# A change to a kernel

A Trainium2 kernel in Tile. Each change is traced through the code before it is run; then its result is given, and at the end why.

## The inputs

From the reference program:

~~~python
D_MODEL = 1024
BATCH = 1
SEQ = 256
DEPTH = 4
N_MIXERS = 3
HEAD_DIM = 64
RMS_EPS = 1e-6
NSA_HEADS = 16
NSA_GROUPS = 4
NSA_REP = NSA_HEADS // NSA_GROUPS
NSA_KV = NSA_GROUPS * HEAD_DIM
CMP_BLOCK = 32
CMP_STRIDE = 16
CMP_HIDDEN = 256
SLC_BLOCK = 64
SLC_TOPK = 16
WINDOW = 512
WIN_QBLOCK = 128
NSA_Q_CHUNK = 64
NSA_IN = NSA_HEADS * HEAD_DIM + 6 * NSA_KV + 3 * NSA_HEADS
NSA_SPLITS = [NSA_HEADS * HEAD_DIM + i * NSA_KV for i in range(7)]
MOBA_HEADS = 16
MOBA_BLOCK = 256
MOBA_TOPK = 3
MOBA_Q_CHUNK = 32
CONV_WIDTH = 3
D_FF = -(-8 * D_MODEL // (3 * 256)) * 256
kernel_name = "hybrid_nsa_moba_shortconv_trunk"
_drawn_inputs = setup_inputs
def setup_inputs(seed: int = 0) -> dict:
    key = jax.random.key(seed)
    ks = jax.random.split(key, 20)
    f32 = jnp.float32
    n_a = (DEPTH + 2) // 3
    n_b = (DEPTH + 1) // 3
    n_c = DEPTH // 3
    def w(k, shape, fan_in):
        return jax.random.normal(k, shape, f32) * (fan_in ** -0.5)
    def gain(k, shape):
        return 1.0 + 0.02 * jax.random.normal(k, shape, f32)
    return {
        "x": jax.random.normal(ks[0], (BATCH, SEQ, D_MODEL), f32),
        "norm_mix": gain(ks[1], (DEPTH, D_MODEL)),
        "norm_ffn": gain(ks[2], (DEPTH, D_MODEL)),
        "norm_final": gain(ks[3], (D_MODEL,)),
        "ffn_w_gate": w(ks[4], (DEPTH, D_MODEL, D_FF), D_MODEL),
        "ffn_w_up": w(ks[5], (DEPTH, D_MODEL, D_FF), D_MODEL),
        "ffn_w_down": w(ks[6], (DEPTH, D_FF, D_MODEL), D_FF),
        "nsa_w_in": w(ks[7], (n_a, D_MODEL, NSA_IN), D_MODEL),
        "nsa_w_out": w(ks[8], (n_a, NSA_HEADS * HEAD_DIM, D_MODEL), NSA_HEADS * HEAD_DIM),
        "nsa_cmp_pos_k": 0.1 * jax.random.normal(ks[9], (n_a, CMP_BLOCK, HEAD_DIM), f32),
        "nsa_cmp_pos_v": 0.1 * jax.random.normal(ks[10], (n_a, CMP_BLOCK, HEAD_DIM), f32),
        "nsa_cmp_k_w1": w(ks[11], (n_a, CMP_BLOCK * HEAD_DIM, CMP_HIDDEN), CMP_BLOCK * HEAD_DIM),
        "nsa_cmp_k_w2": w(ks[12], (n_a, CMP_HIDDEN, HEAD_DIM), CMP_HIDDEN),
        "nsa_cmp_v_w1": w(ks[13], (n_a, CMP_BLOCK * HEAD_DIM, CMP_HIDDEN), CMP_BLOCK * HEAD_DIM),
        "nsa_cmp_v_w2": w(ks[14], (n_a, CMP_HIDDEN, HEAD_DIM), CMP_HIDDEN),
        "moba_w_in": w(ks[15], (n_b, D_MODEL, 3 * MOBA_HEADS * HEAD_DIM), D_MODEL),
        "moba_w_out": w(ks[16], (n_b, MOBA_HEADS * HEAD_DIM, D_MODEL), MOBA_HEADS * HEAD_DIM),
        "conv_w_in": w(ks[17], (n_c, D_MODEL, 3 * D_MODEL), D_MODEL),
        "conv_w": w(ks[18], (n_c, CONV_WIDTH, D_MODEL), CONV_WIDTH),
        "conv_w_out": w(ks[19], (n_c, D_MODEL, D_MODEL), D_MODEL),
    }
def setup_inputs(seed=0):
    import zlib
    import numpy as np
    out = dict(_drawn_inputs(seed))
    spreads = {}
    factors = {'norm_final': 3.001, 'nsa_cmp_pos_k': 6.399}
    for name, (base, spread) in spreads.items():
        noise = np.random.default_rng([zlib.crc32(name.encode()), seed]).standard_normal(out[name].shape)
        drawn = base * np.exp(spread * noise) if base else spread * noise
        out[name] = __import__('jax').numpy.asarray(drawn.astype(out[name].dtype))
    for name, factor in factors.items():
        out[name] = (out[name] * factor).astype(out[name].dtype)
    return out
~~~

## The kernel

This version passes the check below. Parts that the changes do not touch are left out, as marked.

~~~python
from contextlib import ExitStack
import numpy as np
import concourse.bass as bass
import concourse.tile as tile
from concourse import mybir
from concourse.masks import make_identity
F32 = mybir.dt.float32
F32R = mybir.dt.float32r
AF = mybir.ActivationFunctionType
OP = mybir.AluOpType
AX = mybir.AxisListType
PSUM = bass.MemoryType.PSUM
P = 128
D = 1024
S = 256
KT = D // P
NT = S // P
DFF = 2816
FT = DFF // P
DH = 64
EPS = 1e-6
QSCALE = 0.125
NEG = -3.0e38
PART = 8
LAYERS = range(4)
AHEAD = 5
RAW_BUFS = 4
W_BUFS = 5
PR_BUFS = 4
FF_BUFS = 24
ROW_BUFS = 7
PT_BUFS = 5
PS_BUFS = {"A": 4, "B": 3, "C": 1}
NSA_ORDER = ("A K0 q K3 F q F K1 F q F E G K2 q C c0 s D q s T t0 V q s T P q P s T P q T s "
             "c1 s P T t1 s P T s P T P T P").split()
MOBA_ORDER = ("V0 k q k q s k q T s k P q T s k P q T s V1 P T k q s P k T q s P k T q s P T s P O T O O P "
              "O O O O O O O O").split()
OUT_STEPS = [(range(4), range(5)), (range(4), [5]), ([4], range(6)), (range(4), [6]), ([4], [6]), ([5], range(7)),
             (range(4), [7]), ([4], [7]), ([5], [7]), ([6], range(8)), ([7], range(8))]
LO = {"V": "vp", "q": "vp", "nsa_out": "p", "moba_out": "vvvp", "G": "vvp", "K": "vp", "A": "vp", "moba_q": "p", "moba_V": "vp", "moba_k": "vvvp"}
HI = {"q": "aav", "A": "aav", "G": "aav", "K": "av", "nsa_out": "a", "moba_out": "v", "moba_k": "avv", "moba_V": "aav", "moba_q": "avv", "V": "a"}
OUT_BANKS = "AAAB"
CMP_BANK = "B"
GELU = "vector"
CONE = "vector"
NPAIR = 8
NCMP = 15
TANH_C = 0.7978845608028654
class Kernel:
    def __init__(self, ctx, tc, ap):
        self.tc, self.nc, self.ap = tc, tc.nc, ap
        self.const = ctx.enter_context(tc.tile_pool(name="const", bufs=1))
        self.wp = ctx.enter_context(tc.tile_pool(name="wp", bufs=3))
        self.work = ctx.enter_context(tc.tile_pool(name="work", bufs=2))
        self.ps = ctx.enter_context(tc.tile_pool(name="ps", bufs=2, space=PSUM))
        self.pos = 0
# ... lines 57 to 62 left out
    def uid(self, s):
        self.n += 1
        return f"{s}_{self.n}"
    def sb(self, shape, tag, dt=F32, bufs=2):
        return self.work.tile(shape, dt, tag=tag, name=self.uid(tag), bufs=bufs)
    def ff(self, shape, dt=F32R):
        return self.work.tile(shape, dt, tag="ff", name=self.uid("ff"), bufs=FF_BUFS)
    def row(self):
        return self.sb([P, S], "row", bufs=ROW_BUFS)
    def bank(self, tag):
        return self.ps.tile([P, 512], F32, tag=tag, name=self.uid("ps" + tag), bufs=PS_BUFS[tag])
    def load_part(self, q, cut=1):
        t = self.wp.tile([P, PART * P], F32, tag="raw", name=f"raw{q}", bufs=RAW_BUFS)
        n = PART * P // cut
        for i in range(cut):
            self.nc.sync.dma_start(t[:, i * n:(i + 1) * n], self.ap["w"][q, :, i * n:(i + 1) * n])
        self.raw[q] = t
    def split_part(self, q):
        nc = self.nc
        if self.names[q] == "F":
            t = self.wp.tile([P, PART * P], F32, tag="whi", name=f"wf{q}", bufs=W_BUFS)
# ... lines 84 to 86 left out
        if q not in self.raw:
            self.load_part(q)
        src = self.raw.pop(q)
        hi = self.wp.tile([P, PART * P], F32R, tag="whi", name=f"whi{q}", bufs=W_BUFS)
        lo = self.wp.tile([P, PART * P], F32R, tag="wlo", name=f"wlo{q}", bufs=W_BUFS)
        lo_eng, hi_eng = (e.get(self.names[q], d) for e, d in ((LO, "v"), (HI, "a")))
        eng = {"p": nc.gpsimd, "v": nc.vector}[lo_eng[q % len(lo_eng)]]
        copy = {"a": nc.scalar.copy, "v": nc.vector.tensor_copy}[hi_eng[q % len(hi_eng)]]
        n = PART * P // (2 if q < 4 else 1)
        for o in range(0, PART * P, n):
            c = slice(o, o + n)
            copy(hi[:, c], src[:, c])
            eng.tensor_tensor(out=lo[:, c], in0=src[:, c], in1=hi[:, c].bitcast(F32), op=OP.subtract)
        self.parts[q] = (hi, lo)
    def take(self, n=1):
        q, o = divmod(self.pos, PART)
        assert o + n <= PART
        for x in range(q, min(q + AHEAD, self.nblk)):
            if x not in self.parts:
                self.split_part(x)
        self.pos += n
        hi, lo = self.parts[q]
        return hi[:, o * P:(o + n) * P], lo[:, o * P:(o + n) * P]
    def mm3(self, out, wt, act, first, last):
        mm = self.nc.tensor.matmul
        mm(out, wt[0], act[0], start=first, stop=False)
        mm(out, wt[0], act[1], start=False, stop=False)
        mm(out, wt[1], act[0], start=False, stop=last)
    def group_wide(self, outs, acts, ks=range(KT)):
        mm = self.nc.tensor.matmul
        last = (FT if len(acts) == FT else KT) - 1
        todo = [(k, o) for k in ks for o in outs]
        while todo:
            size = min(PART - self.pos % PART, len(todo))
            run = [(k, o, self.take()) for k, o in todo[:size]]
            todo = todo[size:]
            if not todo and self.sums is None:
                self.rms_sums()
            def high(of):
                for k, o, w in of:
                    mm(o, w[0], acts[k].rearrange("p i s -> p (i s)"), start=(k == 0), stop=(k == last))
            high(x for x in run if x[0] < last)
            for k, o, w in run:
                mm(o[:, :S], w[1], acts[k][:, 0, :], start=False, stop=False)
            high(x for x in run if x[0] == last)
    def group(self, outs, acts):
        n = len(acts)
        for k, a in enumerate(acts):
            if k == n - 1 and self.sums is None:
                self.rms_sums()
            for o in outs:
                self.mm3(o, self.take(), (a[:, 0, :], a[:, 1, :]), k == 0, k == n - 1)
    def split(self, dst, src):
        self.nc.scalar.copy(dst[:, 0], src)
        self.nc.vector.tensor_tensor(out=dst[:, 1], in0=src, in1=dst[:, 0].bitcast(F32), op=OP.subtract)
    def prep(self, k, norm):
        nc = self.nc
        h = self.h[k]
        g = self.gain[:, norm, k:k + 1]
        if k == 0:
            self.at = [None] * KT
            self.scaled_rows = []
            self.ssq = None
        if norm < 8:
            a = self.work.tile([P, 2, S], F32R, tag="at", name=self.uid("at"), bufs=8)
# ... lines 152 to 154 left out
        else:
            hg = self.row()
            nc.vector.tensor_scalar(hg, h, g, None, op0=OP.mult)
            self.scaled_rows.append(hg)
        if k == 0:
            self.ssq = self.sb([P, S], "ssq", bufs=1)
            nc.scalar.activation(self.ssq, h, AF.Square)
            return
        sq = self.row()
        nc.scalar.activation(sq, h, AF.Square)
        if k < KT - 1:
            nc.gpsimd.tensor_tensor(out=self.ssq, in0=self.ssq, in1=sq, op=OP.add)
        else:
            self.sq = sq
    def turn_rows(self, k):
        if k == 0:
            self.turned = [[self.bank(c) for _ in range(NT)] for c in "AB"]
        for t in range(NT):
            c = slice(k % 4 * P, (k % 4 + 1) * P)
            self.nc.tensor.transpose(self.turned[k // 4][t][:, c], self.scaled_rows[k][:, t * P:(t + 1) * P],
                                     self.ident)
    def rms_sums(self):
        nc = self.nc
        pt = self.sums = self.bank("C" if self.norm == 8 else "B")
        for t in range(NT):
            c = slice(t * P, (t + 1) * P)
            nc.tensor.matmul(pt[:, t:t + 1], self.ssq[:, c], self.ones, start=True, stop=False)
            nc.tensor.matmul(pt[:, t:t + 1], self.sq[:, c], self.ones, start=False, stop=True)
    def rms_tokens(self):
        nc = self.nc
        v = self.sb([P, NT], "var")
        nc.vector.tensor_scalar(v, self.sums[:, :NT], 1.0 / D, EPS, op0=OP.mult, op1=OP.add)
        self.rstd = self.sb([P, NT], "rstd")
        nc.gpsimd.tensor_tensor(out=self.rstd, in0=v, in1=self.mhalf, op=OP.pow)
    def rms_rows(self):
        nc = self.nc
        pb = self.bank("B")
        for t in range(NT):
            nc.tensor.transpose(pb[:, t * P:(t + 1) * P], self.rstd[:, t:t + 1].to_broadcast([P, P]), self.ident)
        self.rb = self.sb([P, S], "rb", bufs=1)
        nc.vector.tensor_copy(self.rb, pb[:, :S])
    def begin(self, norm):
        self.norm, self.sums, self.rstd, self.rb = norm, None, None, None
        self.late = []
        return self.at
    def project(self, puts, at):
        ps = [self.bank("AABB"[i])[:, :S] for i in range(len(puts))]
        self.group(ps, at)
        self.late += zip(puts, ps)
        if self.rstd is None:
            self.rms_tokens()
            return
        if self.rb is None:
            self.rms_rows()
        for put, p in self.late:
            put(p)
        self.late = []
    def out_step(self, step, acts, norm):
        if step == 0:
            self.outs = {}
        cols, ks = OUT_STEPS[step]
        for m in cols:
            if m not in self.outs:
                self.outs[m] = self.bank("AAAABBAA"[m])
        self.group_wide([self.outs[m] for m in cols], acts, ks)
        if ks[-1] == KT - 1:
            self.put_out([self.outs[m] for m in cols], cols[0], norm)
    def put_out(self, ps, m, norm):
        for i, p in enumerate(ps):
            h = self.h[m + i]
            self.nc.vector.tensor_tensor(out=h, in0=p[:, :S], in1=h, op=OP.add)
            self.nc.vector.tensor_tensor(out=h, in0=p[:, S:], in1=h, op=OP.add)
        for i in range(len(ps)):
            self.prep(m + i, norm)
        if norm == 8:
            for k in range(max(m - 4, 0), m + len(ps) - 4):
                self.turn_rows(k)
    def out_proj(self, acts, norm):
        m = 0
        for n in (4, 1, 1, 1, 1):
            ps = [self.bank(OUT_BANKS[i]) for i in range(n)]
            self.group_wide(ps, acts, range(len(acts)))
            self.put_out(ps, m, norm)
            m += n
    def normed(self, k, norm):
        nc = self.nc
        if k % 2 == 0:
            self.pair = self.sb([P, 2, 2, S], "pt", F32R, bufs=PT_BUFS)
        a, x = self.pair[:, k % 2], self.row()
        nc.vector.scalar_tensor_tensor(x, self.h[k], self.gain[:, norm, k:k + 1], self.rb, op0=OP.mult, op1=OP.mult)
        self.split(a, x)
        return a
    def ffn(self, norm):
        nc = self.nc
        hs, at, final = [], self.begin(norm), []
        def half(dst, p, scale):
            nc.scalar.copy(dst, p[:, S:])
            nc.vector.tensor_tensor(out=dst, in0=p[:, :S], in1=dst, op=OP.add)
            if scale:
                nc.vector.tensor_tensor(out=dst, in0=dst, in1=self.rb, op=OP.mult)
        def act(pg, pu, scale):
            gu = self.sb([P, 2, S], "gu")
            sg, hf = self.row(), self.row()
            half(gu[:, 0, :], pg, scale)
            nc.scalar.activation(sg, gu[:, 0, :], AF.Silu)
            half(gu[:, 1, :], pu, scale)
            nc.vector.tensor_tensor(out=hf, in0=sg, in1=gu[:, 1, :], op=OP.mult)
            h2 = self.ff([P, 2, S])
            self.split(h2, hf)
            hs.append(h2)
        def products(f, a):
            p = [self.bank(c) for c in ("AA", "CB", "AA", "AA", "BB")[f - 2 if f < 4 else 2 + f % 3]]
            for o in p:
                self.group_wide([o], a)
            return p
        ps = [self.bank(c) for c in "AABB"]
        self.group_wide(ps, at)
        self.rms_tokens()
        p = products(2, at)
        self.rms_rows()
        for f in range(2):
# ... lines 276 to 283 left out
        self.out_proj(hs, norm + 1)
    def scaled(self, p):
        f = self.row()
        self.nc.vector.tensor_tensor(out=f, in0=p, in1=self.rb, op=OP.mult)
        return f
    def values(self, at, put):
        ws = [self.take(4) for _ in range(KT)]
        ps = [self.bank("A") for _ in range(NT)]
        mm = self.nc.tensor.matmul
        for k, a in enumerate(at):
            if k == KT - 1 and self.sums is None:
                self.rms_sums()
            for t, p in enumerate(ps):
                s = slice(t * P, (t + 1) * P)
                mm(p, a[:, 0, s], ws[k][0], start=(k == 0), stop=False)
                mm(p, a[:, 0, s], ws[k][1], start=False, stop=False)
                mm(p, a[:, 1, s], ws[k][0], start=False, stop=(k == KT - 1))
        if self.rstd is None:
            self.rms_tokens()
        for t, p in enumerate(ps):
            put(t, p)
    def softmax(self, cols, gates):
        nc = self.nc
        pr = self.sb([P, 3 * S], "pr", bufs=PR_BUFS)
        mn = self.sb([P, 4], "mn", bufs=3)
        den = self.sb([P, 4], "den", bufs=3)
        rc = self.sb([P, 4], "rc", bufs=3)
        for j, (src, c) in enumerate(cols):
            n = c.stop - c.start
            nc.vector.tensor_tensor_reduce(pr[:, c], src, self.mask[:, S - n:], -QSCALE, 3.0e38, OP.add, OP.min,
                                           mn[:, j:j + 1])
        for j, (src, c) in enumerate(cols):
            nc.scalar.activation(pr[:, c], pr[:, c], AF.Exp, bias=mn[:, j:j + 1],
                                 scale=-1.0, accum_out=den[:, j:j + 1])
        nc.vector.reciprocal(rc, den)
        for j, (src, c) in enumerate(cols):
            nc.gpsimd.tensor_scalar(pr[:, c], pr[:, c], rc[:, j:j + 1], gates[j], op0=OP.mult, op1=OP.mult)
        return pr
    def steps(self, order, does):
        n = {}
        for step in order:
            k = step[0]
            n[k] = int(step[1:]) if step[1:] else n.get(k, -1) + 1
            does[k](n[k])
    def put_keys(self, dst, p):
        nc = self.nc
        f = self.scaled(p)
        for i in range(2):
            r = slice(i * DH, (i + 1) * DH)
            nc.scalar.copy(dst[r, 0, i, :], f[r])
            nc.vector.tensor_tensor(out=dst[r, 1, i, :], in0=f[r], in1=dst[r, 0, i, :].bitcast(F32), op=OP.subtract)
    def pad_keys(self):
        for kt in self.keys:
            for a in range(2):
                self.nc.gpsimd.memset(kt[(1 - a) * DH:(2 - a) * DH, :, a, :].bitcast(F32), 0.0)
    def moba(self, norm):
        nc, at = self.nc, self.begin(norm)
        mm = nc.tensor.matmul
        v = [[], []]
        def put_values(t, p):
            r = self.rstd[:, t:t + 1]
            for c in range(2):
                x = self.ff([P, 2, S])
                src = p[:, c * S:(c + 1) * S]
                nc.scalar.activation(x[:, 0, :], src, AF.Identity, scale=r)
                nc.vector.scalar_tensor_tensor(x[:, 1, :], src, r, x[:, 0, :].bitcast(F32), op0=OP.mult,
                                               op1=OP.subtract)
                v[t].append(x)
        qs, outs, prs, pend = [], [], [], []
        def project_k(p):
            self.project([lambda x: self.put_keys(self.keys[p % 4], x)], at)
        def project_q(p):
            q = self.ff([P, 2, S])
            self.project([lambda x: self.split(q, self.scaled(x))], at)
            qs.append(q)
        def scores(p):
            q, kt = qs[p], self.keys[p % 4]
            s = []
            for t in range(NT):
                n = (t + 1) * P
                o = self.bank("A")[:, :2 * n].rearrange("p (a s) -> p a s", a=2)
                c = slice(t * P, (t + 1) * P)
                mm(o, q[:, 0, c], kt[:, 0, :, :n], start=True, stop=False)
                mm(o, q[:, 1, c], kt[:, 0, :, :n], start=False, stop=False)
                mm(o, q[:, 0, c], kt[:, 1, :, :n], start=False, stop=True)
                s.append(o)
            cols = [(s[t][:, i], slice((t + i) * S if t else i * P, (t + i + 1) * S if t else (i + 1) * P))
                    for t in range(NT) for i in range(2)]
            prs.append(self.softmax(cols, [1.0] * 4))
        def turn(p):
            pr = prs[p]
            b0, b1 = self.bank("B"), self.bank("B")
# ... lines 376 to 380 left out
            t0 = self.sb([P, 2, 512], "pt", F32R, bufs=PT_BUFS)
            t1 = self.sb([P, 2, S], "pt", F32R, bufs=PT_BUFS)
            self.split(t0, b0)
            self.split(t1, b1[:, :S])
            pend.append((t0, t1))
        def weigh(p):
            t0, t1 = pend[p]
            o = self.bank("C")
# ... lines 389 to 394 left out
            for i in range(2):
                r = slice(i * DH, (i + 1) * DH)
                src = o[r, i * S:(i + 1) * S]
                nc.scalar.copy(d[r, 0, :], src)
                nc.vector.tensor_tensor(out=d[r, 1, :], in0=src, in1=d[r, 0, :].bitcast(F32), op=OP.subtract)
            outs.append(d)
        self.steps(MOBA_ORDER, {"V": lambda _: self.values(at, put_values), "k": project_k, "q": project_q,
                                "s": scores, "T": turn, "P": weigh, "O": lambda n: self.out_step(n, outs, norm + 1)})
    def nsa(self, j, norm):
        nc, at = self.nc, self.begin(norm)
        mm = nc.tensor.matmul
        w2 = self.sb([P, 2, 2, P], "w2", bufs=1)
        nc.sync.dma_start(w2, self.ap["w2"][j])
        pos = self.sb([P, 2, 16], "pos", bufs=1)
        nc.sync.dma_start(pos, self.ap["cpos"][j])
        xs = [self.sb([P, 656], "pt", bufs=PT_BUFS) for _ in range(2)]
        for a in range(2):
            nc.gpsimd.memset(xs[a][:, 512:], 0.0)
            x = xs[a][:, 512:640].rearrange("p (r c) -> p r c", c=16)
            for i in range(2):
                nc.vector.tensor_copy(x[:, :, i], pos[:, a, 8 * i:8 * i + 8])
        def put_raw(a, gp):
            def put(p):
                f = self.scaled(p)
                for i in range(2):
                    src = f[i * DH:(i + 1) * DH].rearrange("p (c r i) -> p i r c", i=2, r=8)
                    o = (2 * gp + i) * P
                    dst = xs[a][:, o:o + P].rearrange("p (r c) -> p r c", c=16)
                    nc.vector.tensor_copy(dst[:DH], src[:, 0])
                    nc.scalar.copy(dst[DH:], src[:, 1])
            return put
        def project_raw(_):
            self.project([put_raw(a, gp) for a in range(2) for gp in range(2)], at)
        def put_keys(b, gp):
            def put(p):
                f = self.scaled(p)
                for i in range(2):
                    kk = self.keys[2 * gp + i]
                    r, o = slice(i * DH, (i + 1) * DH), slice((1 - i) * DH, (2 - i) * DH)
                    nc.scalar.copy(kk[r, 0, b, :], f[r])
                    nc.scalar.copy(kk[o, 0, b, :], f[r])
                    for eng, d in ((nc.vector, r), (nc.gpsimd, o)):
                        eng.tensor_tensor(out=kk[d, 1, b, :], in0=f[r], in1=kk[r, 0, b, :].bitcast(F32),
                                          op=OP.subtract)
            return put
        gates = self.sb([P, NT, 48], "gates", bufs=1)
        def put_gates(p):
            f = self.scaled(p)
            pg = self.bank("B")
            for t in range(NT):
                nc.tensor.transpose(pg[:, t * P:(t + 1) * P], f[:, t * P:(t + 1) * P], self.ident)
            nc.scalar.activation(gates, pg[:, :S].rearrange("p (t c) -> p t c", t=NT)[:, :, 80:], AF.Exp, scale=-1.0)
            nc.vector.tensor_scalar(gates, gates, 1.0, None, op0=OP.add)
            nc.vector.reciprocal(gates, gates)
        qs = []
        def project_q(_):
            q = self.ff([P, 2, S])
            def put(p):
                f = self.scaled(p)
                for i in range(2):
                    r, o = slice(i * DH, (i + 1) * DH), slice((1 - i) * DH, (2 - i) * DH)
                    nc.scalar.copy(q[r, i, :], f[r])
                    nc.vector.tensor_tensor(out=q[o, i, :], in0=f[r], in1=q[r, i, :].bitcast(F32), op=OP.subtract)
            self.project([put], at)
            qs.append(q)
        hidden, vc, zk = [], [], self.zk
        pc = []
        def compress(n):
            if n == 0:
                pc.append(self.bank("B")[:, :320].rearrange("p (n c) -> p n c", n=4))
            for jj in range(4 * n, 4 * n + 4):
                w = self.take(4)[0]
                for i in range(4):
                    a, hf = divmod(i, 2)
                    x = xs[a]
                    src = bass.AP(tensor=x.tensor, offset=x.offset + jj % 8 * 16 + jj // 8,
                                  ap=[list(x.ap[0]), [P, 5], [1, 16]])
                    mm(pc[0][:, 2 * hf + a], w[:, i * P:(i + 1) * P], src, start=(jj == 0 and i == 0),
                       stop=(jj == 15), skip_group_check=True)
# ... lines 474 to 488 left out
        def compress_keys(_):
            gt = hidden[0]
            pk = self.bank("B")
            for i in range(2):
                mm(pk[:, :DH], w2[:, 0, i, :], gt[:, i, :DH], start=(i == 0), stop=(i == 1))
            src = pk[:, :DH].rearrange("p (g c) -> p g c", g=4)
            nc.scalar.copy(zk[:, :, 112:128], src)
            nc.vector.tensor_tensor(out=zk[:, :, 240:256], in0=src, in1=zk[:, :, 112:128].bitcast(F32), op=OP.subtract)
        def compress_values(_):
# ... lines 498 to 512 left out
            for g in range(4):
                x, o = vc[g], g * P
                for r in range(4):
                    rows = slice(r * 32, (r + 1) * 32)
                    nc.scalar.copy(x[rows, r, :DH], pv[rows, o:o + DH])
                    nc.vector.tensor_tensor(out=x[rows, r, DH:], in0=pv[rows, o + DH:o + P],
                                            in1=x[rows, r, :DH].bitcast(F32), op=OP.subtract)
        ptc = self.sb([P, 4, S], "ptc", F32R, bufs=1)
        phs = []
        def compressed(gp):
            p = self.bank(CMP_BANK)
            for i in range(8):
                q = qs[4 * gp + i // 2][:, i % 2, :]
                for n, c in enumerate((112, 240)):
                    mm(p[:, :S], zk[:, 2 * gp + i // 4, c - 16 * i:c - 16 * i + P], q, start=(i == 0 and n == 0),
                       stop=(i == 7 and n == 1))
            sc = self.row()
            nc.scalar.copy(sc, p[:, :S])
            pq = self.bank(CMP_BANK)
            for t in range(NT):
                nc.tensor.transpose(pq[:, t * P:(t + 1) * P], sc[:, t * P:(t + 1) * P], self.ident)
            pc = self.row()
            p3 = pc.rearrange("p (h c) -> p h c", c=16)
            nc.vector.tensor_tensor(out=pc, in0=pq[:, :S], in1=self.cneg, op=OP.add)
            mx = self.sb([P, 16], "cmx")
            bc = mx[:, :, None].to_broadcast([P, 16, 16])
            nc.vector.tensor_reduce(out=mx, in_=p3, op=OP.max, axis=AX.X)
            nc.vector.tensor_tensor(out=p3, in0=p3, in1=bc, op=OP.subtract)
            nc.scalar.activation(pc, pc, AF.Exp, scale=QSCALE)
            getattr(nc, CONE).tensor_tensor(out=pc, in0=pc, in1=self.cone, op=OP.mult)
            nc.vector.tensor_reduce(out=mx, in_=p3, op=OP.add, axis=AX.X)
            nc.vector.tensor_scalar(mx, mx, 1e-30, None, op0=OP.max)
            nc.vector.reciprocal(mx, mx)
            m2 = mx.rearrange("p (t h) -> p t h", t=NT)
            nc.vector.tensor_tensor(out=m2, in0=m2, in1=gates[:, :, 8 * gp:8 * gp + 8], op=OP.mult)
            nc.vector.tensor_tensor(out=p3, in0=p3, in1=bc, op=OP.mult)
            ph = self.sb([P, 16, 2, 16], "ph", F32R, bufs=1)
            nc.scalar.copy(ph[:, :, 0, :], p3)
            nc.vector.tensor_tensor(out=ph[:, :, 1, :], in0=p3, in1=ph[:, :, 0, :].bitcast(F32), op=OP.subtract)
            phs.append(ph)
        def turn_compressed(gp):
            ph = phs[gp]
            pf = ph.bitcast(F32).rearrange("p (t g r) i c -> p t g (r i c)", t=NT, g=2)
            pt = self.bank(CMP_BANK)
            for g in range(2):
                for t in range(NT):
                    nc.tensor.transpose(pt[:, g * S + t * P:g * S + (t + 1) * P], pf[:, t, g, :], self.ident)
            nc.scalar.copy(ptc[:, 2 * gp:2 * gp + 2, :], pt.rearrange("p (g s) -> p g s", g=2))
        v = [[], []]
        def put_values(t, p):
            r = self.rstd[:, t:t + 1]
            for b in range(2):
                v[t].append([])
                for gp in range(2):
                    x = self.ff([P, 2, 3, DH])
                    o = b * S + gp * P
                    src = p[:, o:o + P].rearrange("p (g d) -> p g d", g=2)
                    nc.scalar.activation(x[:, :, 0::2, :], src[:, :, None, :].to_broadcast([P, 2, 2, DH]),
                                         AF.Identity, scale=r)
                    nc.vector.scalar_tensor_tensor(x[:, :, 1, :], src, r, x[:, :, 0, :].bitcast(F32), op0=OP.mult,
                                                   op1=OP.subtract)
                    v[t][b].append(x.rearrange("p g i d -> p g (i d)"))
        def scores(p):
            kk = self.keys[p // 2]
            s0 = self.bank("A").rearrange("p (i b s) -> p i b s", i=2, b=2)
            s1 = [self.bank("A").rearrange("p (b s) -> p b s", b=2) for _ in range(2)]
            for i in range(2):
                for n in range(2):
                    mm(s0[:, i], qs[p][:, i, :P], kk[:, n, :, :P], start=(n == 0), stop=(n == 1))
            for i in range(2):
                for n in range(2):
                    mm(s1[i], qs[p][:, i, P:], kk[:, n], start=(n == 0), stop=(n == 1))
            prs.append([])
            for i in range(2):
                cols = [(s0[:, i, b], slice(b * P, (b + 1) * P)) for b in range(2)]
                cols += [(s1[i][:, b], slice((1 + b) * S, (2 + b) * S)) for b in range(2)]
                h = 2 * p + i
                g = [gates[:, t, 16 * (b + 1) + h:16 * (b + 1) + h + 1] for t in range(2) for b in range(2)]
                prs[p].append(self.softmax(cols, g))
        prs, pend, outs = [], [], []
        def turn(p):
            b0, b1 = [self.bank("B") for _ in range(2)], self.bank("B")
            for i, pr in enumerate(prs[p]):
# ... lines 596 to 602 left out
                x = self.sb([P, 2, 512], "pt", F32R, bufs=PT_BUFS)
                self.split(x, b0[b])
                t0.append(x)
            t1 = self.sb([P, 2, 512], "pt", F32R, bufs=PT_BUFS)
            self.split(t1, b1)
            pend.append((t0, t1))
        def weigh(p):
            g, (t0, t1) = p // 2, pend[p]
            o = self.bank("C")
# ... lines 612 to 628 left out
            d = self.ff([P, 2, S])
            self.split(d, f)
            outs.append(d)
        def project_keys(i):
            self.project([put_keys(i // 2, i % 2)], at)
        self.steps(NSA_ORDER, {
            "A": project_raw, "K": project_keys, "G": lambda _: self.project([put_gates], at),
            "F": compress, "E": activate, "C": compress_keys, "D": compress_values, "q": project_q,
            "c": compressed, "s": scores,
            "V": lambda _: self.values(at, put_values), "t": turn_compressed, "T": turn, "P": weigh})
        self.out_proj(outs, norm + 1)
    def conv(self, norm):
        nc, at = self.nc, self.begin(norm)
        outs = []
        def puts(c):
            cg, y = self.row(), self.row()
            zt = self.sb([P, 2 * S], "gu")
            nc.gpsimd.memset(zt[:, :2], 0.0)
            z = zt[:, 2:S + 2]
            def put_c(x):
                nc.vector.tensor_tensor(out=cg, in0=x, in1=self.rb, op=OP.mult)
                nc.gpsimd.tensor_tensor(out=cg, in0=cg, in1=self.rb, op=OP.mult)
            def put_u(x):
                nc.vector.tensor_tensor(out=z, in0=x, in1=cg, op=OP.mult)
                cw = self.cw
                nc.vector.tensor_scalar(y, z, cw[:, c, 2:3], None, op0=OP.mult)
                nc.vector.scalar_tensor_tensor(y, zt[:, 1:S + 1], cw[:, c, 1:2], y, op0=OP.mult, op1=OP.add)
                nc.vector.scalar_tensor_tensor(y, zt[:, 0:S], cw[:, c, 0:1], y, op0=OP.mult, op1=OP.add)
                nc.gpsimd.tensor_tensor(out=y, in0=y, in1=self.rb, op=OP.mult)
            def put_b(x):
                f = self.row()
                nc.vector.tensor_tensor(out=f, in0=x, in1=y, op=OP.mult)
                d = self.ff([P, 2, S])
                self.split(d, f)
                outs.append(d)
            return put_c, put_u, put_b
        for c in range(KT):
            if c == 0:
                self.project(puts(c), at)
            else:
                for put in puts(c):
                    self.project([put], at)
        self.out_proj(outs, norm + 1)
    def run(self):
        nc, const, ap = self.nc, self.const, self.ap
        self.gain = const.tile([P, 9, KT], F32, tag="gain", name="gain")
        nc.scalar.dma_start(self.gain, ap["gain"])
        self.h = []
        x = const.tile([P, KT, S], F32, tag="h", name="h")
# ... lines 678 to 680 left out
        for k in range(0, KT, 2):
            nc.sync.dma_start(x[:, k:k + 2, :], ap["xt"][:, k:k + 2, :])
            q = k // 4
            if k % 4 == 0:
                self.raw[q] = self.wp.tile([P, PART * P], F32, tag="raw", name=f"raw{q}", bufs=RAW_BUFS)
# ... lines 686 to 689 left out
        def load(name, shape):
            t = const.tile(shape, F32, tag=name, name=name)
            nc.sync.dma_start(t, ap[name])
            return t
        self.mask = load("mask", [P, S])
        self.cneg = load("cneg", [P, S])
        self.cone = load("cone", [P, S])
        self.cw = load("cw", [P, KT, 3])
        self.ident = const.tile([P, P], F32, tag="ident", name="ident")
        make_identity(nc, self.ident)
        self.ones = const.tile([P, 1], F32, tag="ones", name="ones")
        nc.vector.memset(self.ones, 1.0)
        warm = const.tile([P, 1], F32, tag="warm", name="warm")
        nc.scalar.activation(warm, self.ones, AF.Exp)
        self.mhalf = const.tile([P, NT], F32, tag="mhalf", name="mhalf")
        nc.vector.memset(self.mhalf, -0.5)
        self.keys = [const.tile([P, 2, 2, S], F32R, tag=f"keys{i}", name=f"keys{i}") for i in range(4)]
        self.zk = const.tile([P, 4, 368], F32R, tag="zk", name="zk")
# ... lines 708 to 736 left out
def wide_tiles(w, cols):
    k, n = w.shape[0] // P, len(cols) // P
    return w[:, cols].reshape(k, P, n, P).transpose(0, 2, 1, 3).reshape(k * n, P, P)
def stream():
    r = lambda a, n: np.arange(a, a + n)
    s = []
    def add(step, name, j, cols, rows=r(0, D)):
        s.append((step, name, j, rows, cols))
    def out(name, j, step, n=D):
        for cols in [r(0, 512)] + [r(m * P, P) for m in range(4, KT)]:
            add(step, name, j, cols, r(0, n))
    def pieces(m, name, j, step):
        cols, ks = (np.concatenate([r(x * P, P) for x in of]) for of in OUT_STEPS[m])
        add(step, name, j, cols, ks)
    for i in LAYERS:
        j = i // 3
        n = {}
        if i % 3 == 0:
            for step in NSA_ORDER:
                k = step[0]
                n[k] = m = int(step[1:]) if step[1:] else n.get(k, -1) + 1
                cols = {"A": r(1024, 512), "K": r(1536 + m // 2 * 512 + m % 2 * P, P), "G": r(2480, P),
                        "V": np.concatenate([r(1792, 256), r(2304, 256)]), "q": r(m * P, P)}.get(k)
                if k == "F":
                    add(k, "nsa_cmp_w1", j, r(0, 512), r(m * 512, 512))
                elif cols is not None:
                    add(k, "nsa_w_in", j, cols)
            out("nsa_w_out", j, "nsa_out")
        elif i % 3 == 1:
            for step in MOBA_ORDER:
                k = step[0]
                n[k] = m = int(step[1:]) if step[1:] else n.get(k, -1) + 1
                cols = {"V": r(2048 + m * 512, 512), "k": r(1024 + m * P, P), "q": r(m * P, P)}.get(k)
                if k == "O":
                    pieces(m, "moba_w_out", j, "moba_out")
                elif cols is not None:
                    add("moba_" + k, "moba_w_in", j, cols)
        else:
# ... lines 775 to 784 left out
    return s
def tiles(x):
    x = dict(x)
    x["ffn_gate_up"] = np.concatenate([x["ffn_w_gate"], x["ffn_w_up"]], axis=2)
    x["nsa_cmp_w1"] = np.concatenate([x["nsa_cmp_k_w1"], x["nsa_cmp_v_w1"]], axis=2)
    ts = []
    for _, name, j, rows, cols in stream():
        ts.append(wide_tiles(x[name][j][rows], cols))
    t = np.concatenate(ts)
    assert t.shape[0] % PART == 0
    return np.ascontiguousarray(t.reshape(-1, PART, P, P).transpose(0, 2, 1, 3)).reshape(-1, P, PART * P)
# ... lines 796 to 817 left out
def kernel(**inputs):
# ... lines 819 to 822 left out
    for name, a in layout({k: np.asarray(v) for k, v in inputs.items()}).items():
        a = np.ascontiguousarray(a)
        arrays[f"in_{name}"] = a
        ap[name] = nc.dram_tensor(f"in_{name}", a.shape, mybir.dt.from_np(a.dtype), kind="ExternalInput").ap()
    ap["out"] = nc.dram_tensor("out", (S, D), F32, kind="ExternalOutput").ap()
# ... lines 828 to 832 left out
~~~

## The check

Each version is built for the chip and then run in the instruction-level simulator with its race detector on. The run must end, and the outputs must be finite and agree with the reference within bounds. A version can fail by a data race, a semaphore race, a deadlock, NaN or inf, wrong values, a read of memory that it has not written, or a refusal by the build. The simulator fills memory that was never written with NaN and refuses most reads of bytes that still belong to an earlier tile. Tile gives a tile its slot at its first write; tiles of one tag take their slots in the order in which the code first writes them, while other ready work may be reordered; a deadlock over slots is found when the kernel is built. The race detector takes semaphore waits and drains, with what follows from them, as order. Queue order serves between TensorE's matmuls and transposes, except in the row-tile case below; on another engine it does not order a compute instruction's write after an earlier compute instruction's read, whatever the distance. It also counts as data races, when nothing orders them, two engines on one PSUM bank and 32-partition quadrant, reads included; two matmuls from different row tiles of one tiling mode into one bank and quadrant; and two Pool instructions in which different Q7 cores both read or both write the same 16 partitions, the cores being counted from each operand's start partition. A wait on an engine's compute instruction covers its earlier compute instructions. Most reads of SBUF or PSUM bytes last written under another tensor's name are refused, padding included.

## Change 1, to the kernel above

~~~diff
--- before.py
+++ after.py
@@ -30,16 +30,17 @@
 FF_BUFS = 24
 ROW_BUFS = 7
 PT_BUFS = 5
-PS_BUFS = {"A": 4, "B": 3, "C": 1}
-NSA_ORDER = ("A K0 q K3 F q F K1 F q F E G K2 q C c0 s D q s T t0 V q s T P q P s T P q T s "
-             "c1 s P T t1 s P T s P T P T P").split()
-MOBA_ORDER = ("V0 k q k q s k q T s k P q T s k P q T s V1 P T k q s P k T q s P k T q s P T s P O T O O P "
-              "O O O O O O O O").split()
-OUT_STEPS = [(range(4), range(5)), (range(4), [5]), ([4], range(6)), (range(4), [6]), ([4], [6]), ([5], range(7)),
-             (range(4), [7]), ([4], [7]), ([5], [7]), ([6], range(8)), ([7], range(8))]
+PS_BUFS = {"A": 3, "B": 3, "C": 2}
+NSA_ORDER = ("A K0 q F K2 q F s G F F E g V C T c D x s q K1 t s P T q P s T c q x K3 t P T s q P s c T x q s t P T "
+             "q P s c T x O t P T O O P O O O O O O O O O").split()
+MOBA_ORDER = ("V0 k q k q s k q s T k P q s T k P q s T V1 P k q s T k P q s T k P q s T s P O T T O P O P "
+              "O O O O O O O O O").split()
+OUT_STEPS = [(range(3), range(5)), (range(3), [5]), ([3], range(6)), (range(3), [6]), ([3], [6]), ([4], range(7)),
+             (range(3), [7]), ([3], [7]), ([4], [7]), ([5], range(8)), ([6], range(8)), ([7], range(8))]
+OUT_STEP_BANKS = "AAACBCBA"
 LO = {"V": "vp", "q": "vp", "nsa_out": "p", "moba_out": "vvvp", "G": "vvp", "K": "vp", "A": "vp", "moba_q": "p", "moba_V": "vp", "moba_k": "vvvp"}
 HI = {"q": "aav", "A": "aav", "G": "aav", "K": "av", "nsa_out": "a", "moba_out": "v", "moba_k": "avv", "moba_V": "aav", "moba_q": "avv", "V": "a"}
-OUT_BANKS = "AAAB"
+OUT_BANKS = "AAABCCBA"
 CMP_BANK = "B"
 GELU = "vector"
 CONE = "vector"
@@ -90,8 +91,8 @@
         hi = self.wp.tile([P, PART * P], F32R, tag="whi", name=f"whi{q}", bufs=W_BUFS)
         lo = self.wp.tile([P, PART * P], F32R, tag="wlo", name=f"wlo{q}", bufs=W_BUFS)
         lo_eng, hi_eng = (e.get(self.names[q], d) for e, d in ((LO, "v"), (HI, "a")))
-        eng = {"p": nc.gpsimd, "v": nc.vector}[lo_eng[q % len(lo_eng)]]
-        copy = {"a": nc.scalar.copy, "v": nc.vector.tensor_copy}[hi_eng[q % len(hi_eng)]]
+        eng = {"p": nc.gpsimd, "v": nc.vector}[lo_eng[q % len(lo_eng)] if q >= 4 else "v"]
+        copy = {"a": nc.scalar.copy, "v": nc.vector.tensor_copy}[hi_eng[q % len(hi_eng)] if q >= 4 else "a"]
         n = PART * P // (2 if q < 4 else 1)
         for o in range(0, PART * P, n):
             c = slice(o, o + n)
@@ -136,6 +137,15 @@
                 self.rms_sums()
             for o in outs:
                 self.mm3(o, self.take(), (a[:, 0, :], a[:, 1, :]), k == 0, k == n - 1)
+    def group_low_last(self, outs, acts):
+        mm = self.nc.tensor.matmul
+        tiles = [(a, i, self.take()) for a in acts for i in range(len(outs))]
+        for n, (a, i, w) in enumerate(tiles):
+            for part in range(2):
+                mm(outs[i], w[0], a[:, part, :], start=(n < len(outs) and part == 0), stop=False)
+        self.rms_sums()
+        for n, (a, i, w) in enumerate(tiles):
+            mm(outs[i], w[1], a[:, 0, :], start=False, stop=(n >= len(tiles) - len(outs)))
     def split(self, dst, src):
         self.nc.scalar.copy(dst[:, 0], src)
         self.nc.vector.tensor_tensor(out=dst[:, 1], in0=src, in1=dst[:, 0].bitcast(F32), op=OP.subtract)
@@ -163,7 +173,7 @@
         sq = self.row()
         nc.scalar.activation(sq, h, AF.Square)
         if k < KT - 1:
-            nc.gpsimd.tensor_tensor(out=self.ssq, in0=self.ssq, in1=sq, op=OP.add)
+            (nc.gpsimd if norm else nc.vector).tensor_tensor(out=self.ssq, in0=self.ssq, in1=sq, op=OP.add)
         else:
             self.sq = sq
     def turn_rows(self, k):
@@ -186,6 +196,10 @@
         nc.vector.tensor_scalar(v, self.sums[:, :NT], 1.0 / D, EPS, op0=OP.mult, op1=OP.add)
         self.rstd = self.sb([P, NT], "rstd")
         nc.gpsimd.tensor_tensor(out=self.rstd, in0=v, in1=self.mhalf, op=OP.pow)
+        if self.norm in (0, 2, 6):
+            self.nrstd, self.qrstd = self.sb([P, NT], "nrstd"), self.sb([P, NT], "qrstd")
+            for dst, by in ((self.nrstd, -1.0), (self.qrstd, QSCALE)):
+                nc.gpsimd.tensor_scalar(dst, self.rstd, by, None, op0=OP.mult)
     def rms_rows(self):
         nc = self.nc
         pb = self.bank("B")
@@ -198,8 +212,8 @@
         self.late = []
         return self.at
     def project(self, puts, at):
-        ps = [self.bank("AABB"[i])[:, :S] for i in range(len(puts))]
-        self.group(ps, at)
+        ps = [self.bank("AABB"[i] if len(puts) > 1 else self.single)[:, :S] for i in range(len(puts))]
+        (self.group if self.pos else self.group_low_last)(ps, at)
         self.late += zip(puts, ps)
         if self.rstd is None:
             self.rms_tokens()
@@ -215,7 +229,7 @@
         cols, ks = OUT_STEPS[step]
         for m in cols:
             if m not in self.outs:
-                self.outs[m] = self.bank("AAAABBAA"[m])
+                self.outs[m] = self.bank(OUT_STEP_BANKS[m])
         self.group_wide([self.outs[m] for m in cols], acts, ks)
         if ks[-1] == KT - 1:
             self.put_out([self.outs[m] for m in cols], cols[0], norm)
@@ -232,7 +246,7 @@
     def out_proj(self, acts, norm):
         m = 0
         for n in (4, 1, 1, 1, 1):
-            ps = [self.bank(OUT_BANKS[i]) for i in range(n)]
+            ps = [self.bank(OUT_BANKS[m + i]) for i in range(n)]
             self.group_wide(ps, acts, range(len(acts)))
             self.put_out(ps, m, norm)
             m += n
@@ -263,7 +277,7 @@
             self.split(h2, hf)
             hs.append(h2)
         def products(f, a):
-            p = [self.bank(c) for c in ("AA", "CB", "AA", "AA", "BB")[f - 2 if f < 4 else 2 + f % 3]]
+            p = [self.bank(c) for c in (("AC", "CB")[f - 2] if f < 4 else ("BB", "AA", "CC")[f % 3])]
             for o in p:
                 self.group_wide([o], a)
             return p
@@ -312,9 +326,11 @@
             n = c.stop - c.start
             nc.vector.tensor_tensor_reduce(pr[:, c], src, self.mask[:, S - n:], -QSCALE, 3.0e38, OP.add, OP.min,
                                            mn[:, j:j + 1])
+        m2 = mn.rearrange("p (t i) -> p t i", t=NT)
+        nc.vector.tensor_tensor(out=m2, in0=m2, in1=self.rstd[:, :, None].to_broadcast([P, NT, 2]), op=OP.mult)
         for j, (src, c) in enumerate(cols):
             nc.scalar.activation(pr[:, c], pr[:, c], AF.Exp, bias=mn[:, j:j + 1],
-                                 scale=-1.0, accum_out=den[:, j:j + 1])
+                                 scale=self.nrstd[:, j // 2:j // 2 + 1], accum_out=den[:, j:j + 1])
         nc.vector.reciprocal(rc, den)
         for j, (src, c) in enumerate(cols):
             nc.gpsimd.tensor_scalar(pr[:, c], pr[:, c], rc[:, j:j + 1], gates[j], op0=OP.mult, op1=OP.mult)
@@ -338,6 +354,7 @@
                 self.nc.gpsimd.memset(kt[(1 - a) * DH:(2 - a) * DH, :, a, :].bitcast(F32), 0.0)
     def moba(self, norm):
         nc, at = self.nc, self.begin(norm)
+        self.single = "C"
         mm = nc.tensor.matmul
         v = [[], []]
         def put_values(t, p):
@@ -354,7 +371,7 @@
             self.project([lambda x: self.put_keys(self.keys[p % 4], x)], at)
         def project_q(p):
             q = self.ff([P, 2, S])
-            self.project([lambda x: self.split(q, self.scaled(x))], at)
+            self.project([lambda x: self.split(q, x)], at)
             qs.append(q)
         def scores(p):
             q, kt = qs[p], self.keys[p % 4]
@@ -402,6 +419,7 @@
                                 "s": scores, "T": turn, "P": weigh, "O": lambda n: self.out_step(n, outs, norm + 1)})
     def nsa(self, j, norm):
         nc, at = self.nc, self.begin(norm)
+        self.single = "C"
         mm = nc.tensor.matmul
         w2 = self.sb([P, 2, 2, P], "w2", bufs=1)
         nc.sync.dma_start(w2, self.ap["w2"][j])
@@ -438,11 +456,13 @@
                                           op=OP.subtract)
             return put
         gates = self.sb([P, NT, 48], "gates", bufs=1)
+        rows = []
         def put_gates(p):
-            f = self.scaled(p)
+            rows.append(self.scaled(p))
+        def turn_gates(_):
             pg = self.bank("B")
             for t in range(NT):
-                nc.tensor.transpose(pg[:, t * P:(t + 1) * P], f[:, t * P:(t + 1) * P], self.ident)
+                nc.tensor.transpose(pg[:, t * P:(t + 1) * P], rows[0][:, t * P:(t + 1) * P], self.ident)
             nc.scalar.activation(gates, pg[:, :S].rearrange("p (t c) -> p t c", t=NT)[:, :, 80:], AF.Exp, scale=-1.0)
             nc.vector.tensor_scalar(gates, gates, 1.0, None, op0=OP.add)
             nc.vector.reciprocal(gates, gates)
@@ -450,11 +470,10 @@
         def project_q(_):
             q = self.ff([P, 2, S])
             def put(p):
-                f = self.scaled(p)
                 for i in range(2):
                     r, o = slice(i * DH, (i + 1) * DH), slice((1 - i) * DH, (2 - i) * DH)
-                    nc.scalar.copy(q[r, i, :], f[r])
-                    nc.vector.tensor_tensor(out=q[o, i, :], in0=f[r], in1=q[r, i, :].bitcast(F32), op=OP.subtract)
+                    nc.scalar.copy(q[r, i, :], p[r])
+                    nc.vector.tensor_tensor(out=q[o, i, :], in0=p[r], in1=q[r, i, :].bitcast(F32), op=OP.subtract)
             self.project([put], at)
             qs.append(q)
         hidden, vc, zk = [], [], self.zk
@@ -518,46 +537,49 @@
                     nc.vector.tensor_tensor(out=x[rows, r, DH:], in0=pv[rows, o + DH:o + P],
                                             in1=x[rows, r, :DH].bitcast(F32), op=OP.subtract)
         ptc = self.sb([P, 4, S], "ptc", F32R, bufs=1)
-        phs = []
-        def compressed(gp):
+        phs, scs = [], []
+        def compressed(g):
             p = self.bank(CMP_BANK)
-            for i in range(8):
-                q = qs[4 * gp + i // 2][:, i % 2, :]
+            for i in range(4):
+                q = qs[2 * g + i // 2][:, i % 2, :]
                 for n, c in enumerate((112, 240)):
-                    mm(p[:, :S], zk[:, 2 * gp + i // 4, c - 16 * i:c - 16 * i + P], q, start=(i == 0 and n == 0),
-                       stop=(i == 7 and n == 1))
+                    mm(p[:, :S], zk[:, g, c - 16 * i:c - 16 * i + P], q, start=(i == 0 and n == 0),
+                       stop=(i == 3 and n == 1))
             sc = self.row()
             nc.scalar.copy(sc, p[:, :S])
-            pq = self.bank(CMP_BANK)
+            scs.append(sc)
+        def soften_compressed(g):
+            pq, sc = self.bank(CMP_BANK), scs[g]
             for t in range(NT):
                 nc.tensor.transpose(pq[:, t * P:(t + 1) * P], sc[:, t * P:(t + 1) * P], self.ident)
-            pc = self.row()
-            p3 = pc.rearrange("p (h c) -> p h c", c=16)
-            nc.vector.tensor_tensor(out=pc, in0=pq[:, :S], in1=self.cneg, op=OP.add)
-            mx = self.sb([P, 16], "cmx")
-            bc = mx[:, :, None].to_broadcast([P, 16, 16])
+            half = lambda x: x[:, :S].rearrange("p (t c) -> p t c", t=NT)[:, :, :DH]
+            row = self.row()
+            pc = row[:, :P].rearrange("p (t c) -> p t c", t=NT)
+            p3 = row[:, :P].rearrange("p (h c) -> p h c", c=16)
+            nc.vector.tensor_tensor(out=pc, in0=half(pq), in1=half(self.cneg), op=OP.add)
+            mx = self.sb([P, 8], "cmx")
+            bc = mx[:, :, None].to_broadcast([P, 8, 16])
             nc.vector.tensor_reduce(out=mx, in_=p3, op=OP.max, axis=AX.X)
             nc.vector.tensor_tensor(out=p3, in0=p3, in1=bc, op=OP.subtract)
-            nc.scalar.activation(pc, pc, AF.Exp, scale=QSCALE)
-            getattr(nc, CONE).tensor_tensor(out=pc, in0=pc, in1=self.cone, op=OP.mult)
+            for t in range(NT):
+                nc.scalar.activation(pc[:, t], pc[:, t], AF.Exp, scale=self.qrstd[:, t:t + 1])
+            getattr(nc, CONE).tensor_tensor(out=pc, in0=pc, in1=half(self.cone), op=OP.mult)
             nc.vector.tensor_reduce(out=mx, in_=p3, op=OP.add, axis=AX.X)
             nc.vector.tensor_scalar(mx, mx, 1e-30, None, op0=OP.max)
             nc.vector.reciprocal(mx, mx)
             m2 = mx.rearrange("p (t h) -> p t h", t=NT)
-            nc.vector.tensor_tensor(out=m2, in0=m2, in1=gates[:, :, 8 * gp:8 * gp + 8], op=OP.mult)
+            nc.vector.tensor_tensor(out=m2, in0=m2, in1=gates[:, :, 4 * g:4 * g + 4], op=OP.mult)
             nc.vector.tensor_tensor(out=p3, in0=p3, in1=bc, op=OP.mult)
-            ph = self.sb([P, 16, 2, 16], "ph", F32R, bufs=1)
+            ph = self.sb([P, 8, 2, 16], "ph", F32R)
             nc.scalar.copy(ph[:, :, 0, :], p3)
             nc.vector.tensor_tensor(out=ph[:, :, 1, :], in0=p3, in1=ph[:, :, 0, :].bitcast(F32), op=OP.subtract)
             phs.append(ph)
-        def turn_compressed(gp):
-            ph = phs[gp]
-            pf = ph.bitcast(F32).rearrange("p (t g r) i c -> p t g (r i c)", t=NT, g=2)
+        def turn_compressed(g):
+            pf = phs[g].bitcast(F32).rearrange("p (t r) i c -> p t (r i c)", t=NT)
             pt = self.bank(CMP_BANK)
-            for g in range(2):
-                for t in range(NT):
-                    nc.tensor.transpose(pt[:, g * S + t * P:g * S + (t + 1) * P], pf[:, t, g, :], self.ident)
-            nc.scalar.copy(ptc[:, 2 * gp:2 * gp + 2, :], pt.rearrange("p (g s) -> p g s", g=2))
+            for t in range(NT):
+                nc.tensor.transpose(pt[:, t * P:(t + 1) * P], pf[:, t, :], self.ident)
+            nc.scalar.copy(ptc[:, g, :], pt[:, :S])
         v = [[], []]
         def put_values(t, p):
             r = self.rstd[:, t:t + 1]
@@ -635,10 +657,12 @@
             "A": project_raw, "K": project_keys, "G": lambda _: self.project([put_gates], at),
             "F": compress, "E": activate, "C": compress_keys, "D": compress_values, "q": project_q,
             "c": compressed, "s": scores,
-            "V": lambda _: self.values(at, put_values), "t": turn_compressed, "T": turn, "P": weigh})
-        self.out_proj(outs, norm + 1)
+            "g": turn_gates, "x": soften_compressed,
+            "V": lambda _: self.values(at, put_values), "t": turn_compressed, "T": turn, "P": weigh,
+            "O": lambda n: self.out_step(n, outs, norm + 1)})
     def conv(self, norm):
         nc, at = self.nc, self.begin(norm)
+        self.single = "A"
         outs = []
         def puts(c):
             cg, y = self.row(), self.row()
@@ -757,11 +781,12 @@
                 n[k] = m = int(step[1:]) if step[1:] else n.get(k, -1) + 1
                 cols = {"A": r(1024, 512), "K": r(1536 + m // 2 * 512 + m % 2 * P, P), "G": r(2480, P),
                         "V": np.concatenate([r(1792, 256), r(2304, 256)]), "q": r(m * P, P)}.get(k)
-                if k == "F":
+                if k == "O":
+                    pieces(m, "nsa_w_out", j, "nsa_out")
+                elif k == "F":
                     add(k, "nsa_cmp_w1", j, r(0, 512), r(m * 512, 512))
                 elif cols is not None:
                     add(k, "nsa_w_in", j, cols)
-            out("nsa_w_out", j, "nsa_out")
         elif i % 3 == 1:
             for step in MOBA_ORDER:
                 k = step[0]
~~~

### Trace

1. Hunks in order:
- `PS_BUFS` A 4→3, C 1→2, which still makes 8 banks. New `NSA_ORDER`, `MOBA_ORDER`, `OUT_STEPS`, `OUT_STEP_BANKS`, `OUT_BANKS`.
- `split_part`: parts 0 to 3 take fixed engines, `v` and `a`.
- `group_low_last`: all takes, then high products, `rms_sums`, low products.
- `prep`: the ssq add goes to VectorE for norm 0.
- `rms_tokens`: new `nrstd`, `qrstd`, [P, 2] each.
- `project`: single output in bank `self.single`; first group through `group_low_last`.
- `out_step`, `out_proj`, `products`: new bank letters.
- `softmax`: `mn` times rstd, scale from `nrstd`.
- `moba`, `nsa`: q is no longer scaled; `single = "C"`.
- `put_gates` is cut in two: `G` projects and `g` (`turn_gates`) writes `gates`.
- `compressed` becomes one group of 4 heads, with `x` (`soften_compressed`) and `t` per group. `ph` is [P, 8, 2, 16], two slots.
- `nsa` ends in `O` steps; `conv` sets `single = "A"`; `stream` emits pieces for `O`.

2. The new order, numbered by `steps`: A, K0, q0, F0, K2, q1, F1, s0, G, F2, F3, E, g, V, C, T0, c0, D, x0, s1, q2, K1, t0, s2, P0, T1, q3, P1, s3, T2, c1, q4, x1, K3, t1, P2, T3, s4, q5, P3, s5, c2, T4, x2, q6, s6, t2, P4, T5, q7, P5, s7, c3, T6, x3, O0, t3, P6, T7, O1, O2, P7, O3 to O11.

3. Does stream order match consumption? F adds 512×512, which is 16 tiles, and `compress` takes 4×4. The `OUT_STEPS` sizes are 15+3+6+3+1+7+3+1+1+8+8+8 = 64, equal to 8×8 tiles, and there are 12 O tokens. Running offsets before O1 to O11 are 15, 18, 24, 27, 28, 35, 38, 39, 40, 48, 56. `group_wide` takes one tile at a time, so crossing a part is legal. This closes.

4. `group_low_last`: A takes 32 tiles, parts 0 to 3, before any matmul is written. At part 3, `range(q, min(q + AHEAD, ...))` splits up to part 7, though `W_BUFS` is 5. Can this lock? Parts 5 to 7 wait for parts 0 to 2. The matmuls that release those need only parts 0 to 3 and `at`, and ready work may pass the waiting writes. No cycle follows. Accumulation is sound: start is set only for n < 4 and part 0, each output has its own bank, and stop falls on the last four low products.

5. Banks during A and K0: `ps` holds two A and two B, and `rms_sums` takes the third B. `rms_tokens` reads it, so it is released. K0 uses C, and `rms_rows` takes the freed B. Then the five puts run. Four `late` puts release A and B. This closes.

6. Keys for s0: `scores(0)` reads `self.keys[0]` in both b. K0 is `put_keys(0, 0)` and K2 is `put_keys(1, 0)`, and both ran at once because `rb` exists from K0 on. `qs[0]` exists. For s4, `keys[2]` needs K1 and K3, both earlier. This closes.

7. Scaling: `pr` holds -QSCALE·(score + mask). The activation gives exp(-rstd·pr + rstd·min), since `mn` is [t, i] and j // 2 is t in both `cols` lists. Query tokens lie on partitions, so the factor is right. `nrstd` is made for norms 0, 2 and 6, the two nsa layers and moba. A [P, 1] scale operand is legal on ScalarE by the Trainium skill on ScalarE. `mn` and `rstd` are in SBUF. This closes.

8. Gates for s0: who writes `gates` before `softmax` reads it? `scores` builds `g = [gates[:, t, 16 * (b + 1) + h:...]...]` and at once calls `self.softmax(cols, g)`. Its last loop issues `nc.gpsimd.tensor_scalar(pr[:, c], pr[:, c], rc[:, j:j + 1], gates[j], op0=OP.mult, op1=OP.mult)`. With p = 0, i = 0, the first read is `gates[:, 0, 16:17]`.

9. The only writers are in `turn_gates`: `nc.scalar.activation(gates, pg..., AF.Exp, scale=-1.0)`, then the add and the reciprocal. They run at token `g`, after s0, G, F2, F3 and E. G itself writes only a row through `rows.append(self.scaled(p))`. The old order had G before every s, and the old `put_gates` wrote gates there. In the new one s0 is two places after K2's q and precedes even G.

10. Could deferral save this? `steps` does `does[k](n[k])` immediately, and `softmax` still applies gates inside the call. Dependencies follow the order of the code, so the later write is a write after that read and cannot become its producer. `gates` is a `bufs=1` work tile allocated fresh in `nsa`, and no left-out body runs between its creation and s0: `activate`, `compress_values`, `turn` and `weigh` all come later in the order. In layer 0 the tile has had no write at all, so it does not even have a slot given by a first write. The read is of never-written memory.

11. Remaining places. x0 reads gates after g. c0 reads `zk` after C, and c1, c2, c3 find q3, q5, q7 done. t0 precedes P0, t1 P2, t2 P4, t3 P6. `pr` has four slots: T0 precedes s1, T1 follows s2, so at most two pairs are live. O0 needs outs 0 to 4, all made; O1 needs outs[5] from P5. The moba order, by the same reading, puts V0 and the keys ahead, and its gates are the constant 1.0.

12. For c and x: `half(pq)` picks columns t·128 to t·128+63, and four heads of 16 fill them. The columns above 64 of each zk window are zero or unused. `pc` on `row[:, :P]` is contiguous as (t, 64), so `p3` has 8 heads. `m2` is [t, 4], matching `gates[:, :, 4g:4g+4]`. This closes.

13. Weighing: one certain fault stands, the read of `gates` in s0 before `turn_gates` writes it, met in the first layer on every schedule. The expected sign is a read of unwritten memory rather than a NaN carried on. A refusal by the build for the missing slot is the less likely form.

Verdict before the run: it reads memory that it has not written, or goes out of bounds (chance of passing: 3 in 100).

### Result

The version read memory that it had not written, or went out of bounds.

~~~text
RuntimeError: Attempt to read data for sbuf tensor gates_21_167 (id: 45) accessed memory that's uninitialized
~~~

## Trying a fix

Steps 8 to 10 found this: the message's `gates_21_167` is the `gates` tile that s0's `softmax` reads before token `g` writes it. Moving `s` behind `g` supplies the order; `s` takes no weights, so the stream is untouched. x0 already follows `g`.

~~~diff
--- before.py
+++ after.py
@@ -32,5 +32,5 @@
 PT_BUFS = 5
 PS_BUFS = {"A": 3, "B": 3, "C": 2}
-NSA_ORDER = ("A K0 q F K2 q F s G F F E g V C T c D x s q K1 t s P T q P s T c q x K3 t P T s q P s c T x q s t P T "
+NSA_ORDER = ("A K0 q F K2 q F G F F E g s V C T c D x s q K1 t s P T q P s T c q x K3 t P T s q P s c T x q s t P T "
              "q P s c T x O t P T O O P O O O O O O O O O").split()
 MOBA_ORDER = ("V0 k q k q s k q s T k P q s T k P q s T V1 P k q s T k P q s T k P q s T s P O T T O P O P "
~~~

All three writes of `gates` now precede its first read, while s0 still precedes T0 and keeps its number. The three A banks of s0 are released by its reductions before V needs two, and at most four `pr` tiles are live. The remaining risk is a second fault hidden so far, in the new banks, the unscaled queries or the left-out bodies; the printed counts show none. Chance of passing: 82 in 100.

The patched version passed the check.

The pass confirms that writing `gates` before s0 was all that the check lacked; the patched version was not run on a chip. The patch cures the fault by moving one token, with no added write; Tile makes the read in s0 wait for the writes that now stand before it. It gives up the early place of s0 in the code, ahead of `G`, two `F` steps, `E` and `g`. Moving `G` and `g` ahead of `s` would also supply the write.

## Why change 1 failed

The rule is the check's own: most reads of memory never written are refused, and this one was. Before the change, `put_gates` wrote the tile inside `G`, and `G` stood ahead of every `s`. A chip would be harmed too (not run): by the code, the first softmax pair would be multiplied by whatever bytes lay in that slot, giving wrong attention weights.

The trace in hindsight. Steps 8 and 9 decided it and name the tensor that the message reports.

Step 10 has two slips. "no left-out body runs between its creation and s0": `take` calls `split_part`, whose partly left-out `"F"` branch runs there, first during A, where the first takes of parts 2 and 3 split ahead to parts 6 and 7, which belong to F0. `gates` is a local of `nsa`, so the branch cannot name it. "it does not even have a slot given by a first write": the message names an sbuf tensor with an id in a simulated read, so the program was built with an address for `gates`.

That also settles step 13's doubt about a build refusal: the build accepted it. As a deadlock over slots is found when the kernel is built, the finished build also bears out that the slots in steps 4, 5 and 11 do not lock. The failing run did not reach a comparison of values. The patched version passed it, which bears out the scaling of step 7 and the group layout of step 12.

To carry over. When a change splits a step into a projection and a later finishing step and reorders a token list, find the first token whose body reads the finished tile and check that the finishing token, not just the projection, stands before it.
